# A change to a kernel

A Trainium2 kernel in raw Bass. Each change is traced through the code before it is run; then its result is given, and at the end why.

## The inputs

From the reference program:

~~~python
D_MODEL = 1024
BATCH = 1
SEQ = 128
DEPTH = 4
DEC_BATCH = 1
DEC_SEQ = 128
PAST_LEN = 128
GRID_W = 64
N_MIXERS = 3
N_DN = (DEPTH + 2) // 3
N_SC = (DEPTH + 1) // 3
N_NA = DEPTH // 3
N_DENSE = (DEPTH + 1) // 2
N_MOE = DEPTH // 2
DN_DK = 128
DN_DV = 128
DN_HEADS = D_MODEL // DN_DK
DN_CONV = 3
DN_CHUNK = 64
SC_CONV = 3
NA_HD = 64
NA_HEADS = D_MODEL // NA_HD
WIN_H = 8
WIN_W = 16
NA_QB = WIN_W
NA_KB = 2 * WIN_W
D_FF = 2816
N_EXPERTS = 8
TOP_K = 2
D_FF_EXPERT = 1408
EPS = 1e-6
NEG_INF = -1e30
kernel_name = "hybrid_diffusion_trunk_step"
~~~

The reference program's inputs, by name, type and shape:

~~~text
x_prompt: float32 [1, 128, 1024]
x_sample: float32 [1, 128, 1024]
state_dn: float32 [1, 2, 2, 8, 128, 128]
cache_na_k: float32 [1, 1, 16, 128, 64]
cache_na_v: float32 [1, 1, 16, 128, 64]
c: float32 [1, 1024]
c_ctx: float32 [1024]
ada_w: float32 [4, 1024, 6144]
ada_b: float32 [4, 6144]
norm_mix: float32 [4, 1024]
norm_ffn: float32 [4, 1024]
dn_w_in: float32 [2, 1024, 4096]
dn_w_ab: float32 [2, 1024, 32]
dn_conv: float32 [2, 3, 3072]
dn_a_log: float32 [2, 2, 8]
dn_dt_bias: float32 [2, 2, 8]
dn_norm: float32 [2, 128]
dn_w_out: float32 [2, 1024, 1024]
sc_w_in: float32 [1, 1024, 3072]
sc_conv: float32 [1, 3, 1024]
sc_w_out: float32 [1, 1024, 1024]
na_w_qkv: float32 [1, 1024, 3072]
na_q_norm: float32 [1, 64]
na_k_norm: float32 [1, 64]
na_rpb: float32 [1, 16, 15, 31]
na_w_out: float32 [1, 1024, 1024]
ff_w_gu: float32 [2, 1024, 5632]
ff_w_down: float32 [2, 2816, 1024]
moe_router: float32 [2, 1024, 8]
moe_w_gu: float32 [2, 8, 1024, 2816]
moe_w_down: float32 [2, 8, 1408, 1024]
~~~

## The kernel

This version passes the check below. Parts that the changes do not touch are left out, as marked.

~~~python
from contextlib import ExitStack
import numpy as np
import concourse.bass as bass
from concourse import mybir
ALU = mybir.AluOpType
ACT = mybir.ActivationFunctionType
AX = mybir.AxisListType
F32 = mybir.dt.float32
P = 128
DM = 1024
KC = DM // P
T = 128
NT = 2 * T
DEPTH = 4
# ... lines 15 to 17 left out
DFF, DFE, NE, TOP_K = 2816, 1408, 8, 2
# ... lines 19 to 22 left out
SLOTS = 11
SLOT = 3072
SCR = {"dn": 5, "na": 3}
LEV = 6
HB = 64
# ... lines 28 to 35 left out
RND = NE + EXTRA
assert len(ROUND_CAP) == COLS
CAND = 3 * NE
# ... lines 39 to 97 left out
        self.first, self.slot, self.before, self.arrived = [], [], [], []
# ... lines 99 to 139 left out
PLAN = Plan()
DN_LAYERS = [l for l in range(DEPTH) if KIND[l] == "dn"]
def trunk(nc, a, outs):
    y_p, y_s, new_dn, new_k, new_v = outs
    with ExitStack() as ctx:
        def sb(name, shape):
            return ctx.enter_context(nc.sbuf_tensor(name, shape, F32))
        def sem(name):
            return ctx.enter_context(nc.semaphore(name))
        ring = sb("ring", [P, SLOTS, SLOT])
        xT = sb("xT", [P, KC, NT])
        hT = sb("hT", [P, KC, NT])
# ... lines 152 to 158 left out
        work = sb("work", [P, 10240])
# ... lines 160 to 163 left out
        ps = ctx.enter_context(nc.psum_tensor("ps", [P, 8, 512], F32))
# ... lines 165 to 174 left out
        def wk(off, *dims):
            n = int(np.prod(dims))
            assert off + n <= 10240
            v = work[:, off:off + n]
            if len(dims) == 1:
                return v
            names = "abcd"[:len(dims)]
            return v.rearrange("p (%s) -> p %s" % (" ".join(names), " ".join(names)),
                               **dict(zip(names, dims)))
# ... lines 184 to 193 left out
        W1, W2, W3, W4 = 2048, 4096, 6144, 8192
# ... lines 195 to 205 left out
        back, back_T = wk(9900, 2, P), wk(3072, 2 * P)
        pick, picked = wk(7552, RND, CAND), wk(7864, 2, RND * CAND)
        rk = wk(8488, 2, 2, NE * NE).rearrange("p a b (e f) -> p a b e f", e=NE)
        before_e = wk(8744, 2, NE * NE).rearrange("p a (e f) -> p a e f", e=NE)
        raw, cand, where, taken = wk(8872, 2, NE), wk(8888, 2, CAND), wk(8936, CAND), wk(8960, CAND)
        count, cap_e, rank, high = wk(8984, NE), wk(8992, NE), wk(9060, NE), wk(9068, 2, NE)
        comb_c = wk(9010, 2, CAND)
        iota = wk(9600, P)
        slotv, combv = wk(9728, 2, COLS), wk(9756, 2, COLS)
        col_v, col_w = wk(9784, 2, COLS), wk(9812, 2, COLS)
        hi_lo, w_hi_lo = wk(9840, 2, 2), wk(9844, 2, 2)
        experts_f = wk(9848, COLS)
        rows_at = wk(9876, 2, 2).bitcast(mybir.dt.uint32)
        order_e = wk(9880, COLS).bitcast(mybir.dt.int32)
        rounds = wk(9894, 1).bitcast(mybir.dt.int32)
# ... lines 221 to 226 stand in the diff
        pick2 = [cst[:, C_RK + 8:C_RK + 10], cst[:, C_RK:C_RK + 9:8]]
        qT, kT, zT = wk(W1, KC, NT), wk(W2, KC, NT), wk(W3, KC, NT)
        vtok = wk(W4, H, 2, P)
# ... lines 230 to 236 stand in the diff
        s0_in, ctx_in, rpb_in, rpb_rows, bias_in = (sem("s0_in"), sem("ctx_in"), sem("rpb_in"),
                                                    sem("rpb_rows"), sem("bias_in"))
        state_out = [sem("state_out0"), sem("state_out1")]
        kv_out, y_out = sem("kv_out"), sem("y_out")
        unit_done = sem("unit_done")
        p_pro, p_ss, p_gu, p_ab, p_at = (sem("p_" + n) for n in ("pro", "ss", "gu", "ab", "at"))
        d_ae, d_ar = sem("d_ae"), sem("d_ar")
        piece_in = [sem(f"piece_in{b}") for b in range(BUFS)]
        d_pan, p_as = sem("d_pan"), sem("p_as")
        p_l2, p_vt, p_kt, p_ct, p_fin = (sem("p_" + n) for n in ("l2", "vt", "kt", "ct", "fin"))
        p_gc, p_kk, p_ks, p_w, p_ut, p_y, p_z, p_tz, p_o = (
            sem("p_" + n) for n in ("gc", "kk", "ks", "w", "ut", "y", "z", "tz", "o"))
        p_last = sem("p_last")
        p_s, p_pt, p_av = sem("p_s"), sem("p_pt"), sem("p_av")
        d_chain, d_pro, d_x, d_h, d_prod, d_act, d_mix, d_conv, d_l2, d_vt, d_kt, d_ct = (
            sem("d_" + n) for n in ("chain", "pro", "x", "h", "prod", "act", "mix", "conv", "l2",
                                    "vt", "kt", "ct"))
        d_z = sem("d_z")
# ... lines 255 to 260 stand in the diff
            sem("a_" + n) for n in ("chain", "pro", "sq", "rs", "h", "pj", "sl", "silu", "l2sq", "l2n", "l2r", "gate"))
        a_dec, a_qe, a_ut, a_y, a_z, a_o = (sem("a_" + n) for n in ("dec", "qe", "ut", "y", "z", "o"))
        a_exp, a_pt, a_mix = (sem("a_" + n) for n in ("exp", "pt", "mix"))
        o_z, filled = sem("o_z"), sem("filled")
        moe_in = [sem(f"moe_in{x}") for x in range(SLOTS + 1)]
        moe = {n: sem(f"m_{n}") for n in
# ... lines 267 to 272 left out
        PAIRS = H // 2
        NA_ACC = 7
        NA_PANELS = [1, 3, 2, 2, 0, 3, 3, 2, 0, 0]
# ... lines 276 to 282 stand in the diff
        MIX0 = {0: 0, 1: 4, 3: 8}
        SMALL = {0: 48, 1: 64, 3: 112}
        FFN0 = {0: 0, 2: 22}
# ... lines 286 to 288 left out
        DN_SLOT = [DN_ORDER[0:3], DN_ORDER[3:6], DN_ORDER[6:9]]
# ... lines 290 to 303 left out
        def ps4(b):
            return ps[:, b, :].rearrange("p (c n) -> p c n", c=4)
# ... lines 306 to 334 left out
        def ROWS512(l, core=False):
# ... lines 336 to 338 left out
        def CB(l, b): return scratch(l, 520 * b, 2, 2, 130)
# ... lines 340 to 350 left out
        def _(sp):
# ... lines 352 to 359 left out
            def free(kind, m):
                if kind == "moe":
                    sp.wait_ge(moe["p_dn"], done[0] * 4 + (m - 11 if m in DOWN else 0))
                elif kind == "unit":
                    sp.wait_ge(unit_done, m + 1)
# ... lines 365 to 367 left out
                else:
                    sp.wait_ge(d_mix, 4 if m == 0 else 12)
                    for out in state_out:
                        sp.wait_ge(out, 64 if m == 0 else 128)
            def panel(n, w, n0, width):
                slot_free(n)
                dst = ring[:, PLAN.slot[n], 0:KC * width].rearrange("p (k n) -> p k n", k=KC)
                sp.dma_start(dst, w[:, n0:n0 + width].rearrange("(k p) n -> p k n", p=P)) \
                    .then_inc(slot_in[PLAN.slot[n]], 16)
            def rows(i):
# ... lines 378 to 380 left out
                sp.dma_start(ring[:, PLAN.slot[n], 0:2048],
                             a["ada_w"][l, k * P:(k + 1) * P, 2048 * t:2048 * (t + 1)]) \
                    .then_inc(slot_in[PLAN.slot[n]], 16)
            def ffn_unit(s, landed, gate, up, down):
# ... lines 385 to 388 left out
                sp.dma_start(ring[:, s, 2 * KC * P:SLOT], down).then_inc(landed, 16)
            for l in range(DEPTH):
# ... lines 391 to 412 left out
                def expert(e, j):
                    gu, dn = a["moe_w_gu"][l // 2], a["moe_w_down"][l // 2]
                    e, at = bass.ds(e, 1), PLAN.moe_slot[l]
# ... lines 416 to 441 left out
                if l % 2 == 0:
# ... lines 443 to 445 left out
                    with sp.Fori(1, DFF // DFE) as it:
                        for j in range(SLOTS):
                            sp.wait_ge(unit_done, it * SLOTS + (n0 + j - SLOTS + 1))
# ... lines 449 to 484 left out
        def _(po):
            def rows(k, r0, src):
                po.dma_start(prow[r0:r0 + src.shape[0], k, 0:src.shape[1]], src).then_inc(par_in, 16)
# ... lines 488 to 506 left out
            def dn_states(l):
                i, j = DN_LAYERS.index(l), l // 3
                if isinstance(PLAN.scratch_before[l], int):
                    po.wait_ge(unit_done, PLAN.scratch_before[l] + 1)
# ... lines 511 to 517 left out
            def ffn_panels(l):
                base = PIECE0[l]
                po.wait_ge(d_h, 8 * (2 * l + 2))
                po.wait_ge(a_h, 8 * (2 * l + 2))
# ... lines 522 to 546 left out
            po.wait_ge(unit_done, PLAN.first[0]["in"][0] + 1)
            po.memset(rpb_sb[0:48, :], 0.0).then_inc(o_z, 1)
# ... lines 549 to 553 left out
            po.dma_start(rpad.rearrange("r (c u) -> r c u", u=127),
                         rpb_sb[0:48, None, :].to_broadcast([48, GRID_W, 127])).then_inc(rpb_rows, 16)
# ... lines 556 to 574 left out
            po.wait_ge(a_pj, PJ0[2] + 12)
# ... lines 576 to 589 left out
        def _(pe):
            def mm(out, lhsT, rhs, start=True, stop=True, **kw):
                return pe.matmul(out, lhsT, rhs, start=start, stop=stop, **kw)
            def arrive(n):
                pe.wait_ge(slot_in[PLAN.slot[n]], PLAN.arrived[n])
# ... lines 595 to 613 left out
            def ada(acc, tr=None, buf=None):
# ... lines 615 to 625 left out
                ins.then_inc(unit_done, 1)
            def norm(s):
                for k in range(KC):
                    if k % 2 == 0:
                        pe.wait_ge(a_sq, 4 * s + k // 2 + 1)
                    ins = mm(ps[:, 7, 0:NT], ones, hT[:, k, :], k == 0, k == KC - 1)
# ... lines 632 to 635 left out
            def project(n, b, rhs, s=None, between=None):
                arrive(n)
                w = ring[:, PLAN.slot[n], 0:KC * 256].rearrange("p (k n) -> p k n", k=KC)
                for c in range(2):
                    for k in range(KC):
                        if s is not None and c == 0:
                            pe.wait_ge(d_h, 8 * s + k + 1)
                            pe.wait_ge(a_h, 8 * s + k + 1)
                        ins = mm(ps[:, b, c * NT:(c + 1) * NT], w[:, k, c * P:(c + 1) * P], rhs[:, k, :],
                                 k == 0, k == KC - 1)
# ... lines 646 to 651 stand in the diff
                        pe.wait_ge(a_mix, k + 1)
                    elif k % 2 == 0:
                        pe.wait_ge(d_mix, MIX0[l] + k // 2 + 1)
                pe.wait_ge(d_ar, ada_turned[0])
                n = PLAN.first[l]["out"][0]
                arrive(n)
                w = ring[:, PLAN.slot[n], 0:KC * 256].rearrange("p (k n) -> p k n", k=KC)
                for ks in (range(6), range(6, KC)):
                    for c in range(2):
                        for k in ks:
                            if c == 0:
                                mixed(k)
                            ins = mm(ps[:, 0, c * NT:(c + 1) * NT], w[:, k, c * P:(c + 1) * P], mixT[:, k, :],
                                     c == 0 and k == 0, k == KC - 1, skip_group_check=True)
                ins.then_inc(unit_done, 1)
# ... lines 667 to 678 left out
            def deltanet(l):
# ... lines 680 to 704 left out
                def k_turned(m):
                    pe.wait_ge(d_vt, VT0[l] + 4)
                    pe.wait_ge(d_l2, L20[l] + 6 + 2 * m)
                    for c in range(4):
                        ins = pe.transpose(ps[:, 4 + m, c * P:(c + 1) * P], kT[:, 4 * m + c, 0:P], ident)
                    ins.then_inc(p_kt, 1)
                def l2(*ws):
                    for w in ws:
                        sums(l, w, 2 + w % 2, ones)
                halves = {13: (1,), 14: (4,), 15: (7,)}
                for w in range(16):
                    if 2 <= w < 14:
# ... lines 717 to 724 stand in the diff
                        gates_in()
                    elif w == 12:
                        v_turned(0)
                        v_turned(1)
                        l2(0)
                    elif w == 13:
                        v_turned(2)
                        v_turned(3)
                        l2(2, 3)
                    elif w == 14:
                        gates_sums()
                        l2(5, 6)
# ... lines 737 to 812 left out
                def s_w(lev):
                    def f(h, w, hd, X, Y):
                        pe.wait_ge(a_ut, nth(hd, lev - 1, LEV))
                        pe.wait_ge(d_t, nth(hd, lev - 1, LEV))
                        if lev == 1:
                            pe.wait_ge(d_r0, hd + 1)
                        for (c, r, x), (c2, r2) in zip(crossed(h), straight(h)):
                            at = HB * (c % 2)
                            mm(ps[x, crossing(h % 2), at:at + HB], AT(l, w)[r, c, r], t_of(h, w, c, r))
                            ins = mm(ps[r2, X, at:at + HB], AT(l, w)[r2, c2, r2], t_of(h, w, c2, r2))
                        ins.then_inc(p_w, 1)
                    return f
                def s_ut(lev):
                    def f(h, w, hd, X, Y):
                        pe.wait_ge(d_m, nth(hd, lev - 1, LEV - 1))
                        if lev == LEV - 1:
                            for (c, r, x), (c2, r2) in zip(crossed(h), straight(h)):
                                mm(u_of(Y, c2, r2), MW(l, w)[r2, c2, :], UT(l, w)[r2, 1, c2, :], False, True,
                                   skip_group_check=True)
                                mm(t_crossed(h, c, r), identc[x, :], UT(l, w)[x, 1, c, :], True, False)
                                ins = mm(t_crossed(h, c, r), MW(l, w)[x, c, :], UT(l, w)[x, 1, c, :], False, True)
                            ins.then_inc(p_ut, 1)
                            return
                        for (c, r, x), (c2, r2) in zip(crossed(h), straight(h)):
                            mm(t_crossed(h, c, r), UT(l, w)[x, 1, c, :], MW(l, w)[x, c, :])
                            mm(t_straight(Y, c2, r2), UT(l, w)[r2, 1, c2, :], MW(l, w)[r2, c2, :], False, False,
                               skip_group_check=True)
                        for c, r in blocks():
                            ins = mm(u_of(Y, c, r), MW(l, w)[r, c, :], UT(l, w)[r, 1, c, :], False, False,
                                     skip_group_check=True)
                        ins.then_inc(p_ut, 1)
# ... lines 844 to 910 left out
                keep_warm(6, 4)
                for m in range(4):
# ... lines 913 to 928 stand in the diff
                    pe.wait_ge(ctx_in, 32)
                    pe.wait_ge(d_ar, ada_turned[0])
                    for m in range(2):
# ... lines 932 to 935 left out
                def values_in(n, b):
                    arrive(n)
                    w_v = ring[:, PLAN.slot[n], 0:KC * 256].rearrange("p (k n) -> p k n", k=KC)
                    for g in range(2):
                        for k in range(KC):
                            ins = mm(ps[:, b, g * NT:(g + 1) * NT], hT[:, k, g * P:(g + 1) * P], w_v[:, k, :],
                                     k == 0, k == KC - 1)
                    ins.then_inc(unit_done, 1)
                def k_turned(m):
                    pe.wait_ge(d_l2, L20[l] + 7 + m)
                    for c in range(4):
                        ins = pe.transpose(ps[:, 2 + m, c * P:(c + 1) * P], kT[:, 4 * m + c, 0:P], ident)
                    ins.then_inc(p_kt, 1)
                ada_next[0] = ADA_K * NA_ADA
# ... lines 950 to 956 stand in the diff
                    if 1 <= w <= 8:
                        sums(l, w - 1, 2 + (w - 1) % 2, blk64)
                    elif w == 10:
                        ctx_turned()
                        k_turned(0)
                    elif w == 11:
                        k_turned(1)
                pe.wait_ge(a_pj, PJ0[l] + 12)
# ... lines 965 to 1018 left out
            def experts(l):
# ... lines 1020 to 1022 left out
                for k in range(KC):
                    pe.wait_ge(d_h, 8 * s + k + 1)
                    pe.wait_ge(a_h, 8 * s + k + 1)
# ... lines 1026 to 1052 left out
                def down_rows(c):
                    j = [x for x in range(3) if c in DN_SLOT[x]][0]
                    at = DN_SLOT[j].index(c) * DM
# ... lines 1056 to 1122 left out
                def down_small(q, s, between=None):
# ... lines 1124 to 1127 left out
                    for n in (range(4, 11) if s else range(4)):
# ... lines 1129 to 1132 left out
                        at = c * P if c < 6 else (c - 6) * P + HB
# ... lines 1134 to 1200 left out
                def down_wide(q, n0, n1, turned):
# ... lines 1202 to 1205 left out
                    def part(n, x):
# ... lines 1207 to 1219 left out
                    if n1 == 11:
                        down_landed(q, 9)
                        for x in range(2):
                            part(9, x)
                            part(10, x).then_inc(moe["p_td" if x == 0 else "p_dn"], 1)
                def wide(q):
# ... lines 1226 to 1295 left out
            def ffn(l):
                n0, c0 = PLAN.first[l]["ffn"], FFN0[l]
                revs = DFF // DFE
                def gate_up(it, j, first, between=None):
                    n = n0 + j
                    pe.wait_ge(slot_in[PLAN.slot[n]], it * 48 + PLAN.arrived[n])
# ... lines 1302 to 1304 left out
                    for v in range(2):
                        if v == 1 and between is not None:
                            ada_sums(between)
                        for k in range(KC):
                            if first and j == 0 and v == 0:
                                pe.wait_ge(d_h, 8 * (2 * l + 1) + k + 1)
                                pe.wait_ge(a_h, 8 * (2 * l + 1) + k + 1)
# ... lines 1312 to 1314 left out
                def down(it, j, start=False, stop=False):
# ... lines 1316 to 1322 left out
                    return ins.then_inc(unit_done, 1)
# ... lines 1324 to 1354 left out
            for m in FIN:
                pe.wait_ge(moe["d_res"], done[0] * 4 + (2 * (m % 2) + 2 - 14 * DEPTH))
# ... lines 1357 to 1361 left out
        def _(act):
            chained = [0]
            def link(ins):
                chained[0] += 1
                ins.then_inc(a_chain, 1)
                act.wait_ge(a_chain, chained[0])
            def f(out, in_, fn, **kw):
                return act.activation(out, in_, fn, **kw)
# ... lines 1370 to 1373 left out
            def norm(s):
                act.preload_act_table_set("natural_log_exp_and_others")
                for b in range(4):
# ... lines 1377 to 1382 left out
                    f(hT[:, 2 * b:2 * b + 2, :], xT[:, 2 * b:2 * b + 2, :], ACT.Square).then_inc(a_sq, 1)
# ... lines 1384 to 1387 left out
                for k in range(KC):
                    act.wait_ge(d_nx, 4 * s + k // 2 + 1)
                    f(hT[:, k, P:NT], mixT[:, k, P:NT], ACT.Identity, scale=gscs[:, l, m, k, 1:2],
                      bias=mods[:, l, 24 * m + k, 1:2]).then_inc(a_h, 1)
            def groups(l, srcs, w0, scale, ready, table=True):
# ... lines 1393 to 1401 left out
                for w in range(n):
# ... lines 1403 to 1405 left out
                    act.wait_ge(p_l2, L20[l] + v + 1)
                    if v >= 2:
                        act.wait_ge(d_l2, L20[l] + v - 1)
# ... lines 1409 to 1421 stand in the diff
                        f(CB(l, w % 2).rearrange("p c g n -> p (c g) n")[:, :, 1:129], ps4(w % 2),
                          ACT.Copy).then_inc(a_pj, 1)
                    if 1 <= w <= 12:
# ... lines 1425 to 1434 left out
                groups(l, [pair(qT, w) for w in range(4)] + [pair(kT, w) for w in range(4)], 0, 1.0,
# ... lines 1436 to 1445 left out
                def s_qe(h, w, hd, X, Y):
                    act.wait_ge(d_dec, hd + 1)
                    f(flat(TT(l, w)), flat(TT(l, w)), ACT.Exp).then_inc(a_dec, 1)
                    f(QE(l, w), ps4(X)[:, 1:4:2, :], ACT.Exp).then_inc(a_qe, 1)
                def s_ut(lev):
                    def g(h, w, hd, X, Y):
                        act.wait_ge(p_ut, nth(hd, lev, LEV))
                        u = UTF(l, w)
                        if lev < LEV - 1:
                            x = 4 * HB if lev == 0 else 8 * HB
                            f(u[:, 2 * HB:x], ps[:, Y, 2 * HB:x], ACT.Copy).then_inc(a_ut, 1)
                            return
                        y = 2 * HB * (3 - crossed_d(h))
                        f(u[:, y:y + 2 * HB], ps[:, Y, y:y + 2 * HB], ACT.Copy).then_inc(a_ut, 1)
                    return g
                def s_y(h, w, hd, X, Y):
                    act.wait_ge(p_y, hd + 1)
                    f(flat(MM(l, w)), ps[:, X, :], ACT.Copy).then_inc(a_y, 1)
# ... lines 1464 to 1470 left out
                def s_o(h, w, hd, X, Y):
# ... lines 1472 to 1475 left out
                    f(flat(STG(l, h % 2)), ps[:, X, NT:2 * NT], ACT.Copy).then_inc(a_o, 1)
# ... lines 1477 to 1491 left out
                            s_qe(*head(l, j + 1, lev - 3))
                groups(l, [pair(mixT, m) for m in range(4)], 8, 1.0 / P,
# ... lines 1494 to 1518 stand in the diff
                    if 1 <= w <= 8:
                        v = w - 1
# ... lines 1521 to 1538 left out
                def turned(j):
                    act.wait_ge(p_pt, j + 1)
                    f(PT(j % 2)[:, 0, :], ps[:, 4, 0:384], ACT.Copy).then_inc(a_pt, 1)
                def mixed(j):
                    act.wait_ge(p_av, j + 1)
                    f(mixT[:, j, :], ps[:, 6, 0:NT], ACT.Copy).then_inc(a_mix, 1)
# ... lines 1545 to 1552 left out
            def experts(l):
# ... lines 1554 to 1556 left out
                for m in range(0, 4, 2):
                    act.wait_ge(moe["p_ht"], 4 * i + m + 1)
                    f(h_tok[:, m // 2, 0:512], ps[:, 4 + m, :], ACT.Copy).then_inc(moe["a_ht"], 1)
                n0 = q0 - 3 * i
                def tokens(part, gi, x):
                    k0, k1, n = 3 * part, min(3 * part + 3, KC), x.shape[2]
                    act.wait_ge(moe["p_ga"], gi * 3 + (part + 1))
# ... lines 1564 to 1573 left out
                def turned(q, n, at, count, cols=P, done=1):
# ... lines 1575 to 1577 left out
                    f(ma_T[:, at * P:(at + count) * P].rearrange("p (c n) -> p c n", c=count)[:, :, 0:cols],
                      ps4(6)[:, 0:count, 0:cols], ACT.Copy).then_inc(moe["a_at"], done)
                def output(q, m):
                    act.wait_ge(moe["p_dn"], q * 4 + 4)
                    act.wait_ge(moe["y_out"], m * 64 + 64)
                    f(y_w[:, 0:512], ps[:, 4, :], ACT.Copy).then_inc(moe["a_y"], 1)
# ... lines 1584 to 1590 left out
                def output_small(q, m):
                    act.wait_ge(moe["p_dn"], q * 4 + 4)
                    act.wait_ge(moe["y_out"], m * 64 + 64)
                    f(y_m[0:64, :], ps[0:64, 4, :], ACT.Copy).then_inc(moe["a_y"], 1)
# ... lines 1595 to 1601 left out
                def small(r, row=None):
# ... lines 1603 to 1610 left out
                    f(ma_T[:, 2 * P:5 * P + HB], ps[:, 6, 0:3 * P + HB], ACT.Copy).then_inc(moe["a_at"], 2)
# ... lines 1612 to 1629 left out
                def wide(r):
# ... lines 1631 to 1646 left out
                    f(back_T, ps[:, 7, 0:NT], ACT.Copy).then_inc(moe["a_bt"], 1)
                    act.wait_ge(moe["p_td"], w + 1)
                    act.wait_ge(moe["y_out"], (i + 1) * NARROW * 64 + 64)
                    f(y_w[:, 0:512], ps[:, 4, :], ACT.Copy).then_inc(moe["a_y"], 1)
# ... lines 1651 to 1665 left out
            def ffn(l):
                c0 = FFN0[l]
                def unit(it, j, first):
# ... lines 1669 to 1671 left out
                    f(gate_s[:, j % 3, :], ps[:, FB[j % 3], 0:NT], ACT.Silu).then_inc(a_silu, 1)
# ... lines 1673 to 1679 left out
            for n in (0, 1):
                act.wait_ge(p_fin, n + 1)
                f(fin_half(FIN[n]), ps[:, [0, 1, 6, 7][FIN[n]], :], ACT.Copy).then_inc(a_fin, 1)
        @block.vector
        def _(dve):
            chained = [0]
            def link(ins):
                chained[0] += 1
                ins.then_inc(d_chain, 1)
                dve.wait_ge(d_chain, chained[0])
# ... lines 1690 to 1706 left out
            def ada_rows(acc, buf):
                t = ada_out[0]
                ada_out[0] += 1
                dve.wait_ge(unit_done, PLAN.ada[ADA_K * (t + 1) - 1] + 1)
                cp(buf, ps[:, acc, :]).then_inc(d_ae, 1)
            def modulation(tr):
# ... lines 1713 to 1719 left out
                tt(new, got, bias.to_broadcast([P, 4, 4, 2]), ALU.add).then_inc(d_ar, 1)
# ... lines 1721 to 1725 left out
            def norm(s):
                m = s % 2
                def scaled(b):
                    tt(mixT[:, 2 * b:2 * b + 2, :], xT[:, 2 * b:2 * b + 2, :],
                       rstd[:, None, :].to_broadcast([P, 2, NT]), ALU.mult).then_inc(d_nx, 1)
                dve.wait_ge(a_rs, s + 1)
                scaled(0)
                for b in range(4):
# ... lines 1734 to 1736 left out
                    for k in (2 * b, 2 * b + 1):
                        ts(hT[:, k, 0:P], mixT[:, k, 0:P], gscs[:, s // 2, m, k, 0:1], mods[:, s // 2, 24 * m + k, 0:1],
                           ALU.mult, ALU.add).then_inc(d_h, 1)
# ... lines 1740 to 1746 left out
            def out_proj(l):
                for i in range(4):
                    dve.wait_ge(unit_done, PLAN.first[l]["out"][i] + 1)
                    residual(l, i, i % 2, 16)
            def conv(ys, xs, ws):
                def v(t):
                    return t.rearrange("p (g n) -> p g n", g=2)
                for tap, first in ((1, True), (0, False), (2, False)):
# ... lines 1755 to 1757 left out
                            ins = ts(v(ys[c]), x, ws[c](tap), None, ALU.mult)
                        else:
                            ins = stt(v(ys[c]), x, ws[c](tap), v(ys[c]), ALU.mult, ALU.add)
# ... lines 1761 to 1766 stand in the diff
                    dve.wait_ge(p_ab, 2 * i + 1)
                    ab = ps[:, 6, 0:64].rearrange("p (g d k h) -> p d g k h", g=2, d=2, k=2)
                    link(cp(sv(DTB, 32), ps[:, 6, 64:96]))
                    dtb = sv(DTB, 32)[:, 16:32].rearrange("p (d h) -> p d h", d=2)
                    link(tt(sv(U_, 2, 2, H), ab[:, :, :, 0, :], dtb[:, :, None, :].to_broadcast([P, 2, 2, H]), ALU.add))
# ... lines 1772 to 1774 left out
                if isinstance(PLAN.scratch_before[l], int):
                    dve.wait_ge(unit_done, PLAN.scratch_before[l] + 1)
                for b in range(2):
# ... lines 1778 to 1785 stand in the diff
                    conv([CY(l, b)[:, c, :] for c in range(2)], [CB(l, b)[:, c] for c in range(2)],
                          [lambda tap, n=2 * w + c: par[:, 4 + l, 24 * tap + n:24 * tap + n + 1]
                           for c in range(2)]).then_inc(d_conv, 1)
# ... lines 1789 to 1798 left out
                def z_out(m):
                    dve.wait_ge(unit_done, PLAN.first[l]["in"][12 + m] + 1)
                    cp(pair(zT, m), ps[:, m % 2, :]).then_inc(d_z, 1)
                def l2(*ws):
                    for w in ws:
                        t = pair(qT if w < 4 else kT, w % 4)
                        dve.wait_ge(a_l2r, L20[l] + w + 1)
                        stt(t, t, float(P) ** -0.5 if w < 4 else 1.0, RS(l, w % 2), ALU.mult, ALU.mult) \
                            .then_inc(d_l2, 1)
# ... lines 1808 to 1825 left out
                tt(sv(TG, 32), ps[:, 6, 32:64], sv(GC, 32), ALU.subtract).then_inc(d_gate, 1)
# ... lines 1827 to 1846 left out
                    def f(h, w, hd, X, Y):
                        dve.wait_ge(p_gc, hd + 1)
                        for d in ds:
                            for g in range(2):
                                ins = stt(TT(l, w)[:, 2 * d + g, :], ps4(X)[:, 2 * d + g, :], col(GC, d, g, h),
                                          cap[:, d, :], ALU.subtract, ALU.min)
                        if ds[-1] == 1:
                            ins.then_inc(d_dec, 1)
# ... lines 1855 to 1886 left out
                    def f(h, w, hd, X, Y):
                        dve.wait_ge(p_w, nth(hd, lev - 1, LEV - 1))
                        b = min(X, crossing(h % 2))
                        tt(four(MW(l, w)), ps[:, b:b + 2, 0:2 * HB].rearrange("p d (g n) -> p d g n", g=2),
                           level(lev), ALU.mult).then_inc(d_m, 1)
                    return f
                def s_crossed(lev):
                    def f(h, w, hd, X, Y):
                        dve.wait_ge(p_ut, nth(hd, lev, LEV))
                        t, new = UTF(l, w)[:, 0:2 * HB], ps[:, crossing(h % 2), 2 * HB:4 * HB]
                        if lev == LEV - 1:
                            x = 2 * HB * (2 + crossed_d(h))
                            t = UTF(l, w)[:, x:x + 2 * HB]
                        ins = tt(t, t, new, ALU.add) if 0 < lev < LEV - 1 else cp(t, new)
                        ins.then_inc(d_t, 1)
                    return f
                def s_v(h, w, hd, X, Y):
                    dve.wait_ge(p_tz, hd + 1)
                    tt(VS(l, h % 2), ps4(X)[:, 0:4:2, :], every(BKD, 2, h), ALU.mult)
                    tt(MM(l, w), ps4(X), every(BETA, 4, h), ALU.mult).then_inc(d_v, 1)
# ... lines 1907 to 1910 left out
                for j in range(PAIRS + 1):
# ... lines 1912 to 1919 left out
                    for lev in range(1, LEV if j < PAIRS else 1):
# ... lines 1921 to 1924 left out
                        elif j + 1 < PAIRS:
                            s_dec((lev - 1) % 2)(*head(l, j + 1, (lev - 1) // 2))
                for m in range(4):
# ... lines 1928 to 1932 left out
                    tt(t, t, pair(zT, m), ALU.mult).then_inc(d_mix, 1)
            def shortconv(l):
                u = PLAN.first[l]["in"]
                for b in range(2):
# ... lines 1937 to 1950 stand in the diff
                    tt(mixT[:, 2 * j:2 * j + 2, :], sc_y[:, b], sc_b[:, b], ALU.mult).then_inc(d_mix, 1)
            def attention(l):
                link(ts(sv(GQ, 2)[:, 1:2], par[:, 6, 0:1], sv(GQ, 2)[:, 0:1], None, ALU.mult))
                def normed(w):
                    t = pair(qT if w < 4 else kT, w % 4)
                    dve.wait_ge(a_l2r, L20[l] + w + 1)
                    stt(t, t, sv(GQ, 2)[:, 1:2] if w < 4 else par[:, 6, 1:2], RS(l, w % 2),
                        ALU.mult, ALU.mult).then_inc(d_l2, 1)
                def k_turned(m):
                    dve.wait_ge(p_kt, KT0[l] + m + 1)
# ... lines 1961 to 1967 stand in the diff
                    cp(kctxT[:, 4 * m:4 * m + 4, :].rearrange("p c n -> p (c n)"), ps[:, 6 + m, :]).then_inc(d_ct, 1)
                k_turned(0)
                k_turned(1)
# ... lines 1971 to 2002 left out
            def routing(l):
# ... lines 2004 to 2007 left out
                shape = [P, 2, NE, NE]
# ... lines 2009 to 2022 left out
                tt(e, lg, mx[:, 0:2, None].to_broadcast([P, 2, NE]), ALU.subtract).then_inc(moe["d_lg"], 1)
# ... lines 2024 to 2041 left out
            def overflow(l):
# ... lines 2043 to 2076 left out
                shape = [P, RND, CAND]
# ... lines 2078 to 2080 left out
                part = picked.rearrange("p g (x c) -> p g x c", x=RND)
# ... lines 2082 to 2113 left out
            def experts(l):
# ... lines 2115 to 2130 left out
                def tokens(gi, x):
                    dve.wait_ge(moe["p_ga"], gi * 3 + 2)
                    cp(x[:, 3:6, :].rearrange("p k n -> p (k n)"), ps[:, 2, 0:3 * x.shape[2]]).then_inc(moe["d_xg"], 1)
# ... lines 2134 to 2146 left out
                def wide(r):
# ... lines 2148 to 2221 left out
            def ffn(l):
                c0, revs = FFN0[l], DFF // DFE
                def unit(it, j, first):
                    dve.wait_ge(a_silu, it * SLOTS + (c0 + j + 1))
                    if not first or j >= 3:
                        dve.wait_ge(unit_done, it * SLOTS + (PLAN.first[l]["ffn"] + j - last_in(j) + 1))
# ... lines 2228 to 2293 left out
~~~

## The check

Each version is built for the chip and then run in the instruction-level simulator with its race detector on. The run must end, and the outputs must be finite and agree with the reference within bounds. A version can fail by a data race, a semaphore race, a deadlock, NaN or inf, wrong values, a read of memory that it has not written, or a refusal by the build. The simulator fills memory that was never written with NaN and refuses most reads of bytes that still belong to an earlier tile.

## Change 1, to the kernel above

~~~diff
--- before.py
+++ after.py
@@ -221,6 +221,40 @@
         sc_b, sc_c = wk(W1, 2, 2, NT), wk(W1 + 1024, 2, 2, NT)
         sc_cu = wk(W2, 2, 2, 2, 130)
         sc_y = wk(W3, 2, 2, NT)
+        sc_x = wk(W3 + 1024, 2, NT)
+        SEVEN = {0: list(range(2, 12)), 1: list(range(2, 12)), 2: list(range(2, 8)), 3: list(range(2, 12, 2))}
+        BY_SEVEN = [l for l in range(DEPTH) if SEVEN[l]]
+        SEEN = {l: sum(len(SEVEN[x]) for x in range(l)) for l in range(DEPTH)}
+        T_AT = {0: W4, 1: W4, 2: 0, 3: W4}
+        P1_AT = {0: W3 + 512, 1: 5136, 2: W4 + 512, 3: W3 + 512}
+        S4_AT = {0: W3, 1: W3 + 1536, 2: W4, 3: W3}
+        BANK = {0: (2, 4), 1: (2, 4), 2: (4, 6), 3: (2, 4)}
+        def sums_b(l):
+            return wk(T_AT[l], 4, KC // 2, P)
+        def s4_a(l):
+            return wk(S4_AT[l], KC // 2, P)
+        def first_copy(l, n):
+            return wk(P1_AT[l] + P * (n % 2), P)
+        def u2_of(l):
+            return wk(P1_AT[l] + 2 * P, P)
+        def u43_of(l):
+            return wk(P1_AT[l] + 3 * P, 2, P)
+        def summed(l, n, late=0):
+            return SEEN[l] * 2 + BY_SEVEN.index(l) + 2 * SEVEN[l].index(n) + 2 + late
+        def made(l, n):
+            return SEEN[l] + SEVEN[l].index(n) + 1
+        B4 = hT[:].rearrange("p (q j) n -> p q j n", j=2)
+        def half_b(j, l):
+            return B4[:, :, j, l * P:(l + 1) * P]
+        def half_a(n, i, j):
+            w = ring[:, PLAN.slot[n], 0:KC * 256].rearrange("p (q j n) -> p q j n", q=KC // 2, j=2)
+            return w[:, :, j, i * P:(i + 1) * P]
+        def extra_a(n, x):
+            at = KC * 256 + x * 512
+            return ring[:, PLAN.slot[n], at:at + 512].rearrange("p (q n) -> p q n", q=KC // 2)
+        def product(l, n, x, wide=1):
+            return ps[:, BANK[l][n % 2] + x // 4, (x % 4) * P:(x % 4 + wide) * P]
+        Q1, Q4, Q5, Q7, Q2, Q6, Q3 = range(7)
         acc_ada = wk(W2, 2, 2048)
         piece = [wk(W4, 1024), wk(W4 + 1024, 1024), wk(0, 1024)]
         rows_ffn = wk(1024, 512)
@@ -230,7 +264,7 @@
         ktok = hT[:, 0:4, :].rearrange("p a b -> p (a b)").rearrange("p (h n) -> p h n", h=H)
         na_bias = wk(W3, NH, P)
         na_vtok = wk(W4, 2, DM)
-        rpb_sb = wk(W4 + 512, 127)
+        rpb_sb = wk(W3 + 1920, 127)
         slot_in = [sem(f"slot_in{i}") for i in range(SLOTS)]
         consts_in, x_in, par_in, c_in = sem("consts_in"), sem("x_in"), sem("par_in"), sem("c_in")
         small_in = sem("small_in")
@@ -255,6 +289,7 @@
         d_bias = sem("d_bias")
         d_gate, d_fin, d_nx = sem("d_gate"), sem("d_fin"), sem("d_nx")
         a_fin = sem("a_fin")
+        d_sum = sem("d_sum")
         d_dec, d_qd, d_m, d_r0, d_v, d_t, d_q = (sem("d_" + n) for n in ("dec", "qd", "m", "r0", "v", "t", "q"))
         d_max, d_p, d_pt = (sem("d_" + n) for n in ("max", "p", "pt"))
         a_chain, a_pro, a_sq, a_rs, a_h, a_pj, a_sl, a_silu, a_l2sq, a_l2n, a_l2r, a_gate = (
@@ -276,7 +311,7 @@
         NA_WARM = [0, 0, 0, 0, 0, 0, 0, 0, 0, 5]
         NA_DONE, NA_TURN = (3, 7), (4, 8)
         assert sum(NA_PANELS) == NA_CORE
-        PJ0 = {0: 0, 1: 12, 2: 20, 3: 32}
+        PJ0 = {0: 0, 1: 12, 2: 24, 3: 36}
         SL0 = {0: 0, 3: 12}
         L20 = {0: 0, 2: 12, 3: 20}
         VT0, KT0 = {0: 0, 3: 4}, {0: 0, 2: 2, 3: 4}
@@ -646,6 +681,25 @@
                     if c == 0 and between:
                         between()
                 ins.then_inc(unit_done, 1)
+            def by_seven(l, n):
+                u = PLAN.first[l]["in"][n]
+                def into(x, lhs, rhs):
+                    for q in range(KC // 2):
+                        ins = mm(product(l, n, x), lhs[:, q, :], rhs[:, q, :], q == 0, q == KC // 2 - 1)
+                    return ins
+                t = sums_b(l)
+                arrive(u)
+                if n - 2 in SEVEN[l]:
+                    pe.wait_ge(d_prod, made(l, n - 2))
+                into(Q2, half_a(u, 0, 1), half_b(1, 0))
+                into(Q1, half_a(u, 0, 0), half_b(0, 0))
+                pe.wait_ge(d_sum, summed(l, n))
+                into(Q5, extra_a(u, 0), t[:, 0])
+                into(Q6, extra_a(u, 1), t[:, 1])
+                into(Q7, half_a(u, 1, 0), t[:, 2])
+                into(Q4, half_a(u, 1, 1), t[:, 3])
+                pe.wait_ge(d_sum, summed(l, n, 1))
+                into(Q3, s4_a(l), half_b(1, 1)).then_inc(unit_done, 1)
             def out_proj(l):
                 def mixed(k):
                     if KIND[l] == "na":
@@ -717,8 +771,11 @@
                         pe.wait_ge(a_pj, PJ0[l] + w - 1)
                     elif w >= 14:
                         pe.wait_ge(d_z, 4 * i + w - 13)
-                    project(u[w], w % 2, hT, 2 * l if w == 0 else None,
-                            (lambda w=w: l2(*halves[w])) if w in halves else None)
+                    if w in SEVEN[l]:
+                        by_seven(l, w)
+                    else:
+                        project(u[w], w % 2, hT, 2 * l if w == 0 else None,
+                                (lambda w=w: l2(*halves[w])) if w in halves else None)
                     if l == 0:
                         ada(7, 6, ROWS512(l))
                     if w == 1:
@@ -913,16 +970,11 @@
                     sums(l, 8 + m, 2 + m % 2, ones)
             def shortconv(l):
                 u = PLAN.first[l]["in"]
-                for n in range(12):
-                    j, part = n // 3, n % 3
-                    if n >= 2:
-                        m = n - 2
-                        if m % 3 == 2:
-                            pe.wait_ge(d_prod, m // 3 + 1)
-                        else:
-                            pe.wait_ge(a_pj, PJ0[l] + 2 * (m // 3) + m % 3 + 1)
-                    project(u[n], n % 2, hT, 2 * l if n == 0 else None)
-                pe.wait_ge(a_pj, PJ0[l] + 8)
+                for n in range(2):
+                    project(u[n], n, hT, 2 * l if n == 0 else None)
+                for n in SEVEN[l]:
+                    by_seven(l, n)
+                pe.wait_ge(a_pj, PJ0[l] + 2)
             def attention(l):
                 u = PLAN.first[l]["in"]
                 def ctx_turned():
@@ -950,7 +1002,9 @@
                 for w in range(12):
                     if w >= 2:
                         pe.wait_ge(a_pj, PJ0[l] + w - 1)
-                    if w < 8:
+                    if w in SEVEN[l]:
+                        by_seven(l, w)
+                    elif w < 8:
                         project(u[w], w % 2, hT, 2 * l if w == 0 else None)
                     else:
                         values_in(u[w], w % 2)
@@ -1409,13 +1463,20 @@
                     f(RS(l, v % 2), ps[:, 2 + v % 2, :], ACT.Ln, scale=scale, bias=eps[:, 0:1]).then_inc(a_l2n, 1)
                     act.wait_ge(a_l2n, L20[l] + v + 1)
                     f(RS(l, v % 2), RS(l, v % 2), ACT.Exp, scale=-0.5).then_inc(a_l2r, 1)
+            def first_product(l, n):
+                act.wait_ge(unit_done, PLAN.first[l]["in"][n] + 1)
+                if n - 2 in SEVEN[l]:
+                    act.wait_ge(d_prod, made(l, n - 2))
+                f(first_copy(l, n), product(l, n, Q1), ACT.Copy).then_inc(a_pj, 1)
             def deltanet(l):
                 i = DN_LAYERS.index(l)
                 u = PLAN.first[l]["in"]
                 dest = [pair(t, w) for t in (qT, kT, mixT) for w in range(4)]
                 act.wait_ge(d_conv, 13 * i + 1)
                 for w in range(13):
-                    if w < 12:
+                    if w in SEVEN[l]:
+                        first_product(l, w)
+                    elif w < 12:
                         act.wait_ge(unit_done, u[w] + 1)
                         if w >= 2:
                             act.wait_ge(d_conv, 13 * i + w)
@@ -1494,25 +1555,28 @@
                        lambda w: act.wait_ge(a_o, H * (i + 1)) if w == 0 else None, table=False)
             def shortconv(l):
                 u = PLAN.first[l]["in"]
-                for j in range(4):
-                    if j >= 2:
-                        act.wait_ge(d_mix, MIX0[l] + j - 1)
-                    for part, t in ((0, sc_b), (1, sc_c)):
-                        act.wait_ge(unit_done, u[3 * j + part] + 1)
-                        f(t[:, j % 2].rearrange("p c n -> p (c n)"), ps[:, (3 * j + part) % 2, :],
-                          ACT.Copy).then_inc(a_pj, 1)
+                for n, t in ((0, sc_b), (1, sc_c)):
+                    act.wait_ge(unit_done, u[n] + 1)
+                    f(t[:, 0].rearrange("p c n -> p (c n)"), ps[:, n, :], ACT.Copy).then_inc(a_pj, 1)
+                for n in SEVEN[l]:
+                    first_product(l, n)
             def attention(l):
                 u = PLAN.first[l]["in"]
                 dest = [pair(t, w) for t in (qT, kT) for w in range(4)]
                 for w in range(12):
                     act.wait_ge(unit_done, u[w] + 1)
-                    if w >= 8:
+                    if w in SEVEN[l]:
+                        first_product(l, w)
+                    elif w >= 8:
                         f(na_vtok[:, :, 256 * (w - 8):256 * (w - 7)],
                           ps[:, w % 2, :].rearrange("p (g n) -> p g n", g=2), ACT.Copy).then_inc(a_pj, 1)
                     else:
                         f(dest[w], ps[:, w % 2, :], ACT.Copy).then_inc(a_pj, 1)
                     if w < 8:
-                        act.wait_ge(a_pj, PJ0[l] + w + 1)
+                        if w in SEVEN[l]:
+                            act.wait_ge(d_prod, made(l, w))
+                        else:
+                            act.wait_ge(a_pj, PJ0[l] + w + 1)
                         if w >= 2:
                             act.wait_ge(p_l2, L20[l] + w - 1)
                         f(SQ(l, w % 2), dest[w], ACT.Square).then_inc(a_l2sq, 1)
@@ -1761,6 +1825,41 @@
                     if tap != 2:
                         link(ins)
                 return ins
+            def token_sums(l):
+                t = sums_b(l)
+                dve.wait_ge(d_h, 8 * (2 * l + 1))
+                dve.wait_ge(a_h, 8 * (2 * l + 1))
+                link(tt(t[:, 0], half_b(0, 1), half_b(0, 0), ALU.subtract))
+                tt(t[:, 2], half_b(1, 1), half_b(0, 1), ALU.subtract)
+                link(tt(t[:, 1], half_b(1, 1), t[:, 0], ALU.subtract))
+                tt(t[:, 3], half_b(1, 0), t[:, 1], ALU.subtract).then_inc(d_sum, 1)
+            def early_sums(l, n):
+                if n not in SEVEN[l]:
+                    return
+                u = PLAN.first[l]["in"][n]
+                dve.wait_ge(slot_in[PLAN.slot[u]], PLAN.arrived[u])
+                link(tt(extra_a(u, 0), half_a(u, 1, 0), half_a(u, 1, 1), ALU.add))
+                tt(half_a(u, 1, 0), half_a(u, 0, 0), half_a(u, 1, 0), ALU.subtract)
+                tt(extra_a(u, 1), extra_a(u, 0), half_a(u, 0, 0), ALU.subtract).then_inc(d_sum, 1)
+            def late_sum(l, n):
+                if n not in SEVEN[l]:
+                    return
+                u = PLAN.first[l]["in"]
+                dve.wait_ge(unit_done, u[n - 1] + 1)
+                dve.wait_ge(d_sum, summed(l, n))
+                tt(s4_a(l), half_a(u[n], 0, 1), extra_a(u[n], 1), ALU.subtract).then_inc(d_sum, 1)
+            def combined(l, n, dst):
+                halves = dst if len(dst.shape) == 4 else dst.rearrange("p c (g n) -> p c g n", g=2)
+                p1, u2, u43 = first_copy(l, n), u2_of(l), u43_of(l)
+                def two(x):
+                    return product(l, n, x, 2).rearrange("p (a n) -> p a n", a=2)
+                dve.wait_ge(unit_done, PLAN.first[l]["in"][n] + 1)
+                dve.wait_ge(a_pj, PJ0[l] + n + 1)
+                link(tt(u2, p1, product(l, n, Q6), ALU.add))
+                link(tt(u43, u2[:, None, :].to_broadcast([P, 2, P]), two(Q5), ALU.add))
+                tt(halves[:, 0, 0], p1, product(l, n, Q2), ALU.add)
+                tt(halves[:, 1], u43[:, 1:2, :].to_broadcast([P, 2, P]), two(Q4), ALU.add)
+                tt(halves[:, 0, 1], u43[:, 0], product(l, n, Q3), ALU.add).then_inc(d_prod, 1)
             def deltanet(l):
                 i = DN_LAYERS.index(l)
                 def gates_in():
@@ -1778,8 +1877,19 @@
                     dve.memset(CB(l, b)[:, :, :, 0:1], 0.0)
                     ins = dve.memset(CB(l, b)[:, :, :, 129:130], 0.0)
                 ins.then_inc(d_conv, 1)
+                if SEVEN[l]:
+                    token_sums(l)
+                early_sums(l, 2)
                 for w in range(12):
-                    dve.wait_ge(a_pj, PJ0[l] + w + 1)
+                    if w in SEVEN[l]:
+                        late_sum(l, w + 1)
+                        combined(l, w, CB(l, w % 2)[:, :, :, 1:129])
+                        dve.wait_ge(d_prod, made(l, w))
+                    else:
+                        dve.wait_ge(a_pj, PJ0[l] + w + 1)
+                        late_sum(l, w + 1)
+                    if w >= 1:
+                        early_sums(l, w + 2)
                     if w >= 2:
                         dve.wait_ge(a_sl, SL0[l] + w - 1)
                     b = w % 2
@@ -1937,14 +2047,23 @@
                     dve.memset(sc_cu[:, b, :, :, 0:1], 0.0)
                     ins = dve.memset(sc_cu[:, b, :, :, 129:130], 0.0)
                 link(ins)
-                for j in range(4):
-                    b = j % 2
-                    dve.wait_ge(a_pj, PJ0[l] + 2 * j + 2)
-                    dve.wait_ge(unit_done, u[3 * j + 2] + 1)
-                    tt(sc_cu[:, b].rearrange("p c g n -> p (c g) n")[:, :, 1:129],
-                       sc_c[:, b].rearrange("p c (g n) -> p (c g) n", g=2), ps4((3 * j + 2) % 2),
-                       ALU.mult).then_inc(d_prod, 1)
-                    dve.wait_ge(d_prod, j + 1)
+                token_sums(l)
+                early_sums(l, 2)
+                late_sum(l, 2)
+                early_sums(l, 3)
+                for n in SEVEN[l]:
+                    j, part, b = n // 3, n % 3, n // 3 % 2
+                    late_sum(l, n + 1)
+                    combined(l, n, sc_x if part == 2 else (sc_b, sc_c)[part][:, j % 2])
+                    early_sums(l, n + 2)
+                    if part < 2:
+                        continue
+                    if j == 0:
+                        dve.wait_ge(a_pj, PJ0[l] + 2)
+                    dve.wait_ge(d_prod, made(l, n))
+                    link(tt(sc_cu[:, b].rearrange("p c g n -> p (c g) n")[:, :, 1:129],
+                       sc_c[:, b].rearrange("p c (g n) -> p (c g) n", g=2),
+                       sc_x.rearrange("p c (g n) -> p (c g) n", g=2), ALU.mult))
                     link(conv([sc_y[:, b, c, :] for c in range(2)], [sc_cu[:, b, c] for c in range(2)],
                                [lambda tap, n=2 * j + c: par[:, 5, 8 * tap + n:8 * tap + n + 1]
                                 for c in range(2)]))
@@ -1961,7 +2080,17 @@
                     cp(ktok_na[:, 512 * m:512 * m + 512], ps[:, 2 + m, :]).then_inc(d_kt, 1)
                 dve.wait_ge(bias_in, 64)
                 tt(na_bias, na_bias, cst[:, None, C_NAM:C_NAM + P].to_broadcast([P, NH, P]), ALU.add).then_inc(d_bias, 1)
-                for w in range(8):
+                if SEVEN[l]:
+                    token_sums(l)
+                early_sums(l, 2)
+                late_sum(l, 2)
+                early_sums(l, 3)
+                for n in SEVEN[l]:
+                    late_sum(l, n + 1)
+                    combined(l, n, (qT if n < 4 else kT)[:, 2 * (n % 4):2 * (n % 4) + 2, :])
+                    early_sums(l, n + 2)
+                    normed(n - 2)
+                for w in range(len(SEVEN[l]), 8):
                     normed(w)
                 for m in range(2):
                     dve.wait_ge(p_ct, m + 1)
~~~

### Trace

1. Hunks in order.
- Setup: `sc_x`, the `SEVEN` tables, offsets for sums/S4/P1 in `work`, `BANK` pairs, and views of `hT` and `ring`.
- `rpb_sb` moves from W4+512 to W3+1920; semaphore `d_sum` is added; `PJ0` becomes 0, 12, 24, 36.
- PE: `by_seven` replaces `project` for n in SEVEN in deltanet, shortconv and attention.
- ACT: `first_product` copies Q1; shortconv copies only n=0,1; attention waits on `d_prod`.
- DVE: `token_sums`, `early_sums`, `late_sum`, `combined` and their calls.

2. Algebra. `half_a(n,i,j)` is column block i and k parity j; `half_b(j,l)` is k parity j and token block l. The token sums are T1=B12-B11, T2=B22-T1, T3=B22-B12, and t[3]=B21-T2, the negative of the usual T4. The weight sums are S1=A21+A22, S3=A11-A21 written over A21, S2=S1-A11, S4=A12-S2. In `combined`, u2=P1+Q6. `two(Q5)` covers indices 2 and 3, so u43 is (u2+Q5, u2+Q7). Then C11=P1+Q2. `two(Q4)` covers Q4 and Q5, giving C21 and C22 from u2+Q7, and C12=u43[0]+Q3. With Q4 negated, all four signs are right. S3 is issued after `link` on S1, so A21 has been read; A11 and A12, read early by PE for Q1 and Q2, are never altered.

3. Counts. SEEN is 0, 10, 20, 26.
- Layer 0: token sums make `d_sum` 1, early(2) 2, late(2) at w=1 3, early(3) 4, late(3) at w=2 5. `summed(0,2)` is 2, its late value 3, and `summed(0,3)` is 4. The last, n=11, is 20 and 21.
- Layer 1 starts from 21: token sums 22, and `summed(1,2)`=20+1+2=23, which is early(2).
- Layer 3 starts from 21+21+13=55: token sums 56, early(2) 57; `summed(3,2)`=52+3+2=57. Then late(2) is 58, early(4) at w=2 is 59, late(4) at w=3 is 60, matching n=4.
- `a_pj` gives 12 per layer: 2+10, 2+10, 2+6+4, and 12. The kept `po.wait_ge(a_pj, PJ0[2] + 12)` still means the last value copy.

4. Do PE, DVE and ACT block each other? PE for n needs early(n), issued by DVE at n-2 or before the loop, and late(n), issued at n-1 or before the loop, once `unit_done` shows n-1. DVE's `combined(n)` needs only unit n and ACT's copy. Attention, n=2: `normed(0)` needs `a_l2r` from ACT at w=1 and PE's sums at w=1. At n=3, `normed(1)` needs PE's sums at w=2, which follow unit 2 and ACT's square of w=1. Last trip n=7: ACT at w=8, v=7 waits `d_l2` for `normed(5)`, which DVE reaches at n=7. Values 6 and 7 follow in the remaining loop. No cycle appears.

5. Reuse inside the seven-product path. `by_seven(n)` waits `made(l,n-2)`, so both banks of its parity were drained. `first_copy` has two buffers and the same wait. `s4_a` is single; `late_sum` waits `unit_done, u[n - 1] + 1`, after PE's Q3 read. `u2` and `u43` belong to DVE alone, their dependent reads linked. ACT reads Q1's bank before its `a_pj`, and DVE's first PSUM read follows that count, so the two readers never share the bank. Each `tt` has at most one PSUM input.

6. Accumulation groups. Four 128-column groups share a bank. The Trainium skill's PSUM page says `first_mm` clears bits of the whole bank, not data; each group here finishes its four matmuls before the next starts, so none loses its partial sum.

7. Space. `extra_a` ends at 2048+1024=3072, exactly SLOT; panels fill 0:2048. DVE waits `slot_in` for that panel, and the slot is reloaded only after the unit, so the old tenant is gone. T at W4 ends at 10240, the limit of `wk`. Layer 1: sc_cu ends at 5136, P1 runs 5136..5776, sc_x is W3+1024..1536, S4 W3+1536..2048; no overlap. Layer 0: S4 and P1 stay below W3+1152, clear of `rpb_sb`. Layer 2: S4 and P1 overlap `na_vtok`, whose first write is ACT's w=8, after its wait on `made(2,7)`; PE's S4 read precedes that through `unit_done`.

8. Does moved `rpb_sb` meet `acc_ada` or `zT`? `acc_ada` spans W2..W4, but DVE writes it only in the dense ffn, and the memset waits for the first unit. `zT` reaches column 1920 only at the fourth `z_out`, after v_turned in PE order. The wait that orders it with the DMA's read is in lines not printed, and no fault follows from that.

9. Shortconv's removed waits. ACT's waits on `d_mix` protected sc_b and sc_c; buffers for n>=2 are now rewritten by DVE after its own reads. For j=0, `dve.wait_ge(a_pj, PJ0[l] + 2)` covers ACT's two copies. Before each product, `made(l,n)` also covers the earlier sc_b and sc_c writes. sc_x and sc_cu are linked. PE's final wait on PJ0+2 covers banks 0 and 1, and `d_mix` covers the rest.

10. Are banks 2..5 free at their next use? Layer 2's `ctx_turned` takes banks 6 and 7 at w=10 after `a_pj` PJ0+9; ACT issued that copy after passing `made(2,7)`. Layer 0's `l2(0)` into bank 2 follows squares that ACT issues after the silu of w=11, hence after `combined(11)`. `v_turned(0)` and `v_turned(1)` come earlier, at w=12, where the printed wait is only `a_pj` PJ0+11. `k_turned`, which waits on `d_vt`, uses banks 4 and 5; if v_turned does too, bank 4 or 5 may still be read by `combined(11)`. Its banks and its own wait are not printed, so this stays open. Layer 3 never uses banks 4 and 5 for products, since all its n are even.

11. Forecast: products, counts, orders and printed overlaps agree. The riskiest new access is PE's next write to a product bank; inside the path `pe.wait_ge(d_prod, made(l, n - 2))` closes it, while v_turned in layer 0 remains the doubt, and would be a race. A pass is the likelier result.

Verdict before the run: it passes the check (chance of passing: 62 in 100).

### Result

The version passed the check.

## Why change 1 passed

A near version failed with a data race:

~~~text
RaceCondition: Single-core race (core 0)
READ(work) without proper synchronization with prior op WRITE(work) which is DVE instruction #1076, but this READ is only synchronized with DVE instructions through #1075.
Prior Instruction I-18760 : DVE TensorTensor wait:S[d_sum]>=44 out=[dt.float32@work_set+8192:[[10240, 128], [1, 512]]] in=[dt.float32@ring_set+18688:[[33792, 128], [512, 4], [1, 128]], dt.float32@ring_set+20992:[[33792, 128], [1, 512]]] op=AluOpType.subtract  update:S[d_sum]++1
[cut]
~~~

From that version to this one:

~~~diff
--- before.py
+++ after.py
@@ -2084,6 +2084,6 @@
                     token_sums(l)
                 early_sums(l, 2)
+                late_sum(l, 2)
                 early_sums(l, 3)
-                late_sum(l, 2)
                 for n in SEVEN[l]:
                     late_sum(l, n + 1)
~~~

The tightest place is the single counter `d_sum`, which carries both the early and the late weight sums. A wait on it means the right thing only if DVE issues them in the order that `summed` assumes.

For layer 2, `SEEN` is 20 and its place in `BY_SEVEN` is 2. The counter starts at 42 and `token_sums` makes it 43. With `early_sums(l, 2)`, `late_sum(l, 2)`, `early_sums(l, 3)` it reads 44, 45, 46. This matches `summed(2,2)` = 44, its late value 45 and `summed(2,3)` = 46. The loop then goes on to 55, which is `summed(2,7,1)`.

The near version issued `early_sums(l, 3)` before `late_sum(l, 2)`, so 45 came from the wrong instruction. `pe.wait_ge(d_sum, summed(l, n, 1))` could then open before `s4_a` was written.

The message fits. The write waits `S[d_sum]>=44`, goes to `work`+8192 (`S4_AT[2]` = W4) and subtracts `extra_a(u, 1)` from `half_a(u[n], 0, 1)`. The read was covered only through DVE #1075, one short of #1076. The reader is not named; in the printed code only PE's Q3 matmul reads `s4_a`.

The rule, that a count stands for a given write only in the assumed issue order, comes from the code and the message.

The trace in hindsight. The outcome was right, but the deciding order was not worked out. Step 3 counts `d_sum` for layers 0, 1 and 3 and takes layer 2 only as a total of 13. The attention order 44, 45, 46 is not written down, and step 11 names PE's next write to a product bank, not the S4 read, as the riskiest access.

A false step. Step 6, "Four 128-column groups share a bank": the first bank of a pair holds four, the second three (Q2, Q6, Q3).

Step 7 leans on left-out `slot_free`, and step 8 on unprinted waits. Step 10 relies on unprinted silu and `v_turned` lines. The pass means that the simulator's detector reported no race at the open `v_turned` and `rpb_sb` doubts; it settles nothing about the chip.

To carry over. Where one semaphore counts two kinds of write by a formula, list the increments in issue order for every layer's own prologue and loop, and match each wait value to the write that it is meant to cover.
